# A change to a kernel

A Trainium2 kernel in raw Bass for eight cores. Each change is traced through the code before it is run; then its result is given, and at the end why.

## The inputs

From the reference program:

~~~python
D_MODEL = 2048
BATCH = 2
SEQ = 4096
DEPTH = 1
HEAD_DIM = 128
N_HEADS_DIL = 8
D_DIL = N_HEADS_DIL * HEAD_DIM
DIL_PATTERNS = ((128, 1), (512, 4), (2048, 16))
BLOCK = 128
N_GROUPS_SG = 4
SG_CHUNK = 128
SG_GROUP_DIM = 128
D_SG = N_GROUPS_SG * SG_GROUP_DIM
N_HEADS_MEM = 4
D_MEM_ATTN = N_HEADS_MEM * HEAD_DIM
N_MEM = 256
D_MIX = D_DIL + D_SG + D_MEM_ATTN
D_IN_PROJ = 3 * D_DIL + 2 * D_SG + D_MEM_ATTN
N_BUCKETS = 32
MAX_DISTANCE = 2048
D_FF = -(-(8 * D_MODEL) // (3 * 256)) * 256
DEEPNORM_ALPHA = (2 * DEPTH) ** 0.25
DEEPNORM_BETA = (8 * DEPTH) ** -0.25
LN_EPS = 1e-5
kernel_name = "hybrid_dilated_sgmlp_memxattn_deepnorm_block"
def setup_inputs(seed: int = 0) -> dict:
    key = jax.random.key(seed)
    ks = jax.random.split(key, 20)
    n = jax.random.normal
    f32 = jnp.float32
    return {
        "x": n(ks[0], (BATCH, SEQ, D_MODEL), f32),
        "mem": n(ks[1], (BATCH, N_MEM, D_MODEL), f32),
        "w_in": n(ks[2], (DEPTH, D_MODEL, D_IN_PROJ), f32) * D_MODEL ** -0.5,
        "rel_bias": n(ks[3], (N_BUCKETS, N_HEADS_DIL), f32) * 0.5,
        "sg_ln_g": 1.0 + 0.02 * n(ks[4], (DEPTH, D_SG), f32),
        "sg_ln_b": 0.02 * n(ks[5], (DEPTH, D_SG), f32),
        "w_spatial": n(ks[6], (DEPTH, N_GROUPS_SG, SG_CHUNK, SG_CHUNK), f32) * SG_CHUNK ** -0.5,
        "b_spatial": 1.0 + 0.02 * n(ks[7], (DEPTH, N_GROUPS_SG, SG_CHUNK), f32),
        "w_mem_kv": n(ks[8], (DEPTH, D_MODEL, 2 * D_MEM_ATTN), f32) * D_MODEL ** -0.5,
        "w_out": n(ks[9], (DEPTH, D_MIX, D_MODEL), f32) * (D_MIX ** -0.5 * DEEPNORM_BETA),
        "ln1_g": 1.0 + 0.02 * n(ks[10], (DEPTH, D_MODEL), f32),
        "ln1_b": 0.02 * n(ks[11], (DEPTH, D_MODEL), f32),
        "w_gate": n(ks[12], (DEPTH, D_MODEL, D_FF), f32) * D_MODEL ** -0.5,
        "w_up": n(ks[13], (DEPTH, D_MODEL, D_FF), f32) * D_MODEL ** -0.5,
        "w_down": n(ks[14], (DEPTH, D_FF, D_MODEL), f32) * (D_FF ** -0.5 * DEEPNORM_BETA),
        "ln2_g": 1.0 + 0.02 * n(ks[15], (DEPTH, D_MODEL), f32),
        "ln2_b": 0.02 * n(ks[16], (DEPTH, D_MODEL), f32),
    }
~~~

## The kernel

This version passes the check below. Parts that the changes do not touch are left out, as marked.

~~~python
import contextlib
import math
import numpy as np
import concourse.bass as bass
import concourse.mybir as mybir
from concourse.bass_utils import run_bass_kernel_spmd
F32 = mybir.dt.float32
BF16 = mybir.dt.bfloat16
AF = mybir.ActivationFunctionType
ALU = mybir.AluOpType
K = 1024
NF = 44
ALPHA = float(2.0 ** 0.25)
SCALE = float(128.0 ** -0.5)
LN_EPS = 1e-5
TZROW = 128 * 385 + 128
SBUF_BASE = 16512
GROW = 384
VOWN, VR1H, VR4H, V16A = 0, 1, 2, 3
NVST = 12
KS = [range(0, 1), range(1, 2)] + [range(2 * i, 2 * i + 2) for i in range(1, 7)] + [range(14, 15), range(15, 16)]
KG = [range(4 * i, 4 * i + 4) for i in range(4)]
KA = list(range(8, 16)) + list(range(7))
KB = KA + [7]
MEM_OF = {0: [0, 1], 1: [2], 2: [3], 3: [4], 4: [5], 5: [6], 6: [7], 7: []}
GU_ORDER = [(f, tb) for tb in range(2) for f in range(3)] + [(f, tb) for f in range(3, NF) for tb in range(2)]
DN_ORDER = ([(c, t) for c in range(6) for t in range(8)] + [(6, 0), (6, 1), (7, 0), (7, 1)]
            + [(c, t) for t in range(2, 8) for c in (6, 7)])
OWN_T = list(range(16, 24))
HALO_T = list(range(15, -1, -1))
NORM_AT = {1: 0, 3: 1, 6: 2, 8: 3, 11: 4, 13: 5, 15: 6, 18: 7}
V_ORDER = [(p, t) for p in range(4) for t in OWN_T] + [(p, t) for p in range(4) for t in HALO_T]
V_SEQ = {pt: n for n, pt in enumerate(V_ORDER)}
def head_units(h):
    units = [("r1", i) for i in range(4)] + [("r4", i) for i in range(4)] + [("r16", i) for i in range(4)]
    for j, i in enumerate(MEM_OF[h]):
        units.insert(6 + 4 * j, ("mem", i))
    return units
LAG = 2
SEQ = [(h,) + u for h in range(8) for u in head_units(h)]
def feed_plan(groups, n):
    left, pos, plan = len(groups), 0, []
    end = {g: i for i, g in enumerate(groups)}
    for i in range(2 * n):
        m = -(-left // max(2 * n - 1 - i, 1))
        plan.append((m, sorted((g for g, e in end.items() if pos <= e < pos + m), key=end.get)))
        pos, left = pos + m, left - m
    return [plan[2 * i:2 * i + 2] for i in range(n)]
def unit_buffers():
    st_n = pt_n = 0
    st_of, pt_of, st_prev, pt_prev, st_last, pt_last = {}, {}, {}, {}, {}, {}
    for h in range(8):
        for u in head_units(h):
            key = (h,) + u
            if u[0] != "mem":
                st_of[key] = st_n % 2
                st_prev[key] = st_last.get(st_n % 2)
                st_last[st_n % 2] = key
                st_n += 1
            slots = []
            for _ in range(2 if u[0] == "mem" else 1):
                slots.append(pt_n % 4)
                pt_n += 1
# ... lines 64 to 68 left out
def cols(t, start, step, n):
    return t[:, start:start + step * (n - 1) + 1:step]
def build_program():
    nc = bass.Bass("TRN2", target_bir_lowering=False)
    def din(name, shape):
        return nc.dram_tensor(name, shape, F32, kind="ExternalInput")
# ... lines 75 to 80 left out
    d_winqk = din("winqk", [8, 128, 16 * 256])
    d_winv = din("winv", [4, 128, 16 * 256])
    d_winsg = din("winsg", [4, 128, 16 * 256])
    d_wkv = din("wkv", [4, 128, 16 * 256])
    d_wout = din("wout", [4, 128, 16 * 512])
# ... lines 86 to 99 left out
    d_out = nc.dram_tensor("out", [1024, 2048], F32, kind="ExternalOutput")
    d_g = nc.dram_tensor("gtab", [1, 24 * GROW], F32)
    d_tz = nc.dram_tensor("tz", [1, 24 * TZROW], F32)
    d_vd = nc.dram_tensor("vd", [4, 3072 * 256], BF16)
    d_x1 = nc.dram_tensor("x1d", [1024, 2048], F32)
    d_wdb = nc.dram_tensor("wdb", [128, NF * 256], BF16)
    d_wob = nc.dram_tensor("wob", [4, 128, 16 * 512], BF16)
    def bcast_rows(handle, n):
        return bass.AP(handle, 0, [[0, 128], [1, n]])
    def piece(handle, i):
        return handle.ap()[i].rearrange("p (k c) -> p k c", c=256)
    def A(name, shape, dt, off):
        return nc.alloc_sbuf_tensor_at(name, shape, dt, offset=SBUF_BASE + int(off))
# ... lines 113 to 115 left out
    ocatT = A("ocatT", [128, 16, 1024], BF16, 96 * K)
    ring = [A(f"ring{i}", [128, 16, 256], BF16, (128 + 8 * i) * K) for i in range(4)]
    def headset(b, off):
        return dict(QT=A(f"QT{b}", [128, 1024], BF16, off), Q16=A(f"QS{b}", [128, 16, 64], BF16, off + 2 * K),
                    KN=A(f"KN{b}", [128, 1536], BF16, off + 4 * K), KH=A(f"KH{b}", [128, 16, 128], BF16, off + 7 * K),
                    KO=A(f"KO{b}", [128, 16, 64], BF16, off + 11 * K))
# ... lines 122 to 183 left out
    def sg_of(n):
        return (sge if n < 6 else sgt)[n % 2]
    def hT_ap(f, cs):
        return hTa[:, f, cs] if f < 32 else hTb[:, f - 32, cs]
    def Yc(c):
        return Y0[:, :, :] if c == 0 else Y1[:, c - 1, :, :] if c < 5 else Y5[:, :, :]
    def y_pieces(t):
        return ((Y1[:, :, t, :], 256, 4), (Y5[:, t:t + 1, :], 1280, 1), (Y0[:, t:t + 1, :], 0, 1),
                (Yr[t % 4][:, :].rearrange("p (c d) -> p c d", d=256), 1536, 2))
    def Yt(c, t):
        return Yc(c)[:, t, :] if c < 6 else Yr[t % 4][:, (c - 6) * 256:(c - 5) * 256]
    def xtile(k, t):
        if t < 16:
            return xTh[:, t // 4, k, (t % 4) * 128:(t % 4 + 1) * 128]
        return xTo[:, k, (t - 16) * 128:(t - 15) * 128]
# ... lines 199 to 202 left out
    def slots_of(n):
        h = SEQ[n][0]
        return plans[h][n - sum(len(head_units(x)) for x in range(h))]
    def unit_index(n):
        return n - sum(len(head_units(x)) for x in range(SEQ[n][0]))
    def head_ends(n):
        return n + 1 == len(SEQ) or SEQ[n + 1][0] != SEQ[n][0]
    def qk_names(h):
        own = [("q", h, 0), ("q", h, 1), ("ko", h, 0), ("ko", h, 1)]
        halo = [("kh", h, tb) for tb in ((3, 2, 1, 0) if h < 7 else (3, 0, 1, 2))]
        return halo + own if h == 7 else own + halo
    def by_dve(name):
        if name[0] == "v":
            return V_SEQ[name[1:]] % 2 == 0
        if name[0] == "km":
            return name[1] % 2 == 0
        if name[0] == "vm":
            return name[2] % 2 == 0
        return name[0] in ("ko", "kh") and name[2] in ((0,) if name[0] == "ko" else (3, 1))
    with contextlib.ExitStack() as st:
        psf = [st.enter_context(nc.psum_tensor(f"psf{i}", [128, 512], F32)) for i in range(8)]
        def sem(name):
            return st.enter_context(nc.semaphore(name))
        full = [sem(f"full{b}") for b in range(8)]
        free = [sem(f"free{b}") for b in range(8)]
        p0_in = [sem(f"p0_in{s}") for s in range(10)]
        ring_in = [sem(f"ring_in{i}") for i in range(4)]
        xth_in = [sem(f"xth_in{i}") for i in range(4)]
        c0_in, c1_in, c2_in, ln1g_in, ln1b_in, ln2_in = sem("c0_in"), sem("c1_in"), sem("c2_in"), sem("ln1g_in"), sem("ln1b_in"), sem("ln2_in")
        vg_in = [sem(f"vg_in{s}") for s in range(4)]
        mem_in, kvs_in = sem("mem_in"), [sem("kvs_in0"), sem("kvs_in1")]
        g_out, tz_out = sem("g_out"), sem("tz_out")
        vst_out = [sem(f"vst_out{i}") for i in range(NVST)]
        v1_in, v4_in, v16_in = sem("v1_in"), sem("v4_in"), sem("v16_in")
        t1_in, t4_in, t16_in = sem("t1_in"), sem("t4_in"), sem("t16_in")
        wo_in, wob_out = [sem(f"wo_in{c}") for c in range(4)], sem("wob_out")
        xc0_in, xr_in = sem("xc0_in"), [sem(f"xr_in{i}") for i in range(3)]
        x1_out = [sem(f"x1_out{t}") for t in range(8)]
        wdb_out, wd7_in = sem("wdb_out"), [sem(f"wd7_in{i}") for i in range(4)]
        gu_in, wd_in = [sem(f"gu_in{i}") for i in range(3)], [sem("wd_in0"), sem("wd_in1")]
        y_in, out_done = [sem(f"y_in{c}") for c in range(6)], sem("out_done")
        yr_in, yr_out = [sem(f"yr_in{i}") for i in range(4)], [sem(f"yr_out{i}") for i in range(4)]
        consts = sem("consts")
        sg_var, sg_std, vln_ready, mixed = sem("sg_var"), sem("sg_std"), sem("vln_ready"), sem("mixed")
        t16o_set = sem("t16o_set")
        u_ready, vg_ready = sem("u_ready"), sem("vg_ready")
        p_ready = [sem(f"p_ready{i}") for i in range(4)]
        rdm_ready, rden, normed = sem("rdm_ready"), sem("rden"), sem("normed")
        ln1_var, ln1_std, x1_piece, xb_piece = sem("ln1_var"), sem("ln1_std"), sem("x1_piece"), sem("xb_piece")
        ln2_var, ln2_std, y_piece = sem("ln2_var"), sem("ln2_std"), sem("y_piece")
        dve_step, act_step = sem("dve_step"), sem("act_step")
        PS = {}
        def bank(name):
            return psf[PS[name][0]]
        def wait_full(e, name):
            e.wait_ge(full[PS[name][0]], PS[name][1])
        def wait_free(e, name):
            e.wait_ge(free[PS[name][0]], PS[name][1])
        p_nth, p_n = {}, [0] * 4
        for h in range(8):
            for u in head_units(h):
                if u[0] != "mem":
                    s = pt_of[(h,) + u][0]
                    p_n[s] += 1
                    p_nth[(h,) + u] = p_n[s]
        with nc.Block() as block:
            @block.tensor
            def _(e):
                def begin(name):
                    n = len(PS)
                    PS[name] = (n % 8, n // 8 + 1)
                    if n >= 8:
                        e.wait_ge(free[n % 8], n // 8)
                    return psf[n % 8]
                GT = [(g, tb) for g in range(4) for tb in range(2)]
# ... lines 278 to 282 left out
                        if s % 5 < 4:
                            for k in KS[s]:
                                for g, tb in GT:
                                    e.matmul(bank(("u", half, g, tb))[:, :], lhsT=uw[:, k, g * 128:(g + 1) * 128],
                                             rhs=xTo[:, k, tb * 512:(tb + 1) * 512], start=(k == 8 * half), stop=False)
                        else:
                            for g, tb in GT:
                                for k in KS[s]:
                                    ins = e.matmul(bank(("u", half, g, tb))[:, :], lhsT=uw[:, k, g * 128:(g + 1) * 128],
                                                   rhs=xTo[:, k, tb * 512:(tb + 1) * 512], start=False, stop=(k == 8 * half + 7))
                                ins.then_inc(full[PS["u", half, g, tb][0]], 1)
                def vg_half(half):
                    for s in range(2):
                        e.wait_ge(vg_in[2 * half + s], 32)
                        for t in range(8):
                            ps = begin(("vg", half, t)) if s == 0 else bank(("vg", half, t))
                            for k in KG[2 * half + s]:
                                ins = e.matmul(ps[:, :], lhsT=xTo[:, k, t * 128:(t + 1) * 128], rhs=wsg[:, k, :],
                                               start=(k == 8 * half), stop=(k == 8 * half + 7))
                            if s == 1:
                                ins.then_inc(full[PS["vg", half, t][0]], 1)
                for half in range(2):
                    u_half(half)
                    vg_half(half)
                def group(name, lhs, rhs, width=512, n=16):
                    ps = begin(name)
                    for k in range(n):
                        ins = e.matmul(ps[:, 0:width], lhsT=lhs(k), rhs=rhs(k), start=(k == 0), stop=(k == n - 1))
                    ins.then_inc(full[PS[name][0]], 1)
                def v_group(p, t):
                    group(("v", p, t), lambda k: xtile(k, t), lambda k: ring[p][:, k, :], 256)
                def mix_group(i):
                    g, half = i // 2, i % 2
                    pv = begin(("mix", i))[:, :].rearrange("p (c i) -> p c i", i=128)
                    e.wait_ge(vln_ready, 4 * half + 4)
                    for ch in range(4):
                        ins = e.matmul(pv[:, ch, :], lhsT=vln[:, 4 * half + ch, g * 128:(g + 1) * 128], rhs=wsTm[:, g, :],
                                       start=True, stop=True)
                    ins.then_inc(full[PS["mix", i][0]], 1)
                for p in range(4):
                    e.wait_ge(ring_in[p], 16)
                    if p == 1:
                        e.wait_ge(consts, 3)
                        for r in range(3):
                            ps = begin(("rel", r))
                            e.matmul(ps[:, 0:384], lhsT=relrep[:, :, :].rearrange("p a h -> p (a h)"), rhs=ohs[:, r, :],
                                     start=True, stop=True).then_inc(full[PS["rel", r][0]], 1)
                    if p == 2:
                        e.wait_ge(consts, 4)
                    for j, t in enumerate(OWN_T):
                        v_group(p, t)
                        if p >= 2 and j % 2 == 1:
                            mix_group(2 * (j // 2) + (p - 2))
                def halo_values(p):
                    for t in HALO_T:
                        if p == 0 and t % 4 == 3:
                            e.wait_ge(xth_in[t // 4], 32)
                        v_group(p, t)
                def qm_groups(heads, slot, loads):
                    e.wait_ge(ring_in[slot], 16 * loads)
                    for h in heads:
                        for tb in range(2):
                            group(("qm", h, tb), lambda k: ring[slot][:, k, (h % 2) * 128:(h % 2 + 1) * 128],
                                  lambda k: xTo[:, k, tb * 512:(tb + 1) * 512])
                halo_values(0)
                halo_values(1)
                e.wait_ge(mem_in, 16)
                for h in range(4):
                    if h % 2 == 0:
                        e.wait_ge(kvs_in[h // 2], 16)
                    group(("km", h), lambda k: kvs[h // 2][:, k, (h % 2) * 128:(h % 2 + 1) * 128], lambda k: memTb[:, k, :], 256)
                halo_values(2)
                for pi in range(2):
                    e.wait_ge(kvs_in[pi], 32)
                    for mt in range(2):
                        group(("vm", pi, mt), lambda k: memTb[:, k, mt * 128:(mt + 1) * 128], lambda k: kvs[pi][:, k, :], 256)
                qm_groups((0, 1), 1, 2)
                halo_values(3)
                qm_groups((2, 3), 2, 2)
                def qk_feed(h):
                    e.wait_ge(ring_in[h % 2], 16 * (h // 2 + (2 if h % 2 == 0 else 3)))
                    sl = ring[h % 2]
                    for name in qk_names(h):
                        c0 = 0 if name[0] == "q" else 128
                        ps = begin(name)
                        for k in range(16):
                            rhs = xTh[:, name[2], k, :] if name[0] == "kh" else xTo[:, k, name[2] * 512:(name[2] + 1) * 512]
                            ins = e.matmul(ps[:, :], lhsT=sl[:, k, c0:c0 + 128], rhs=rhs, start=(k == 0), stop=(k == 15))
                            if k == 15:
                                ins.then_inc(full[PS[name][0]], 1)
                            yield
                def wo0_feed():
                    e.wait_ge(wo_in[0], 32)
                    e.wait_ge(mixed, 8)
                    wait_free(e, ("mn", 7))
                    for t, k in WO0:
                        ps = begin(("wo0", t)) if k == KA[0] else bank(("wo0", t))
                        stop = k == (6 if t >= 2 else 5)
                        if t == 2 and k == 6:
                            e.wait_ge(normed, 7)
                        ins = e.matmul(ps[:, :], lhsT=ocatT[:, k, t * 128:(t + 1) * 128], rhs=woc[0][:, k, :],
                                       start=(k == KA[0]), stop=stop)
                        if stop:
                            ins.then_inc(full[PS["wo0", t][0]], 1)
                        yield
                def scores(h, kind, i):
                    H = hs[h % 2]
                    QT, KN, Q16, KH, KO = H["QT"], H["KN"], H["Q16"], H["KH"], H["KO"]
                    if kind == "mem":
                        hm, tb = i // 2, i % 2
                        wait_free(e, ("qm", hm, tb))
                        if i == 0:
                            wait_free(e, ("km", 3))
# ... lines 396 to 503 left out
                def wo_mm(c, t, ps, j):
                    k = KB[j]
                    ins = e.matmul(ps[:, :], lhsT=ocatT[:, k, t * 128:(t + 1) * 128], rhs=woc[c][:, k, :],
                                   start=(j == 0), stop=(j == 15))
                    if j == 15:
                        ins.then_inc(full[PS["wo", t, c][0]], 1)
                def transposes(t):
                    e.wait_ge(xb_piece, 3 * t + 3)
                    for half in range(2):
                        pb = begin(("tr", t, half))[:, :].bitcast(BF16)
                        for kk in range(8):
                            k = half * 8 + kk
                            ins = e.transpose(out=pb[:, kk * 128:(kk + 1) * 128], in_=xb[t % 2][:, k * 128:(k + 1) * 128],
                                              identity=identb[:, :])
                        ins.then_inc(full[PS["tr", t, half][0]], 1)
                def wo_c0(t):
                    ps = begin(("wo0b", t))
                    if t < 2:
                        e.matmul(ps[:, :], lhsT=ocatT[:, 6, t * 128:(t + 1) * 128], rhs=woc[0][:, 6, :], start=True, stop=False)
                    e.matmul(ps[:, :], lhsT=ocatT[:, 7, t * 128:(t + 1) * 128], rhs=woc[0][:, 7, :],
                             start=(t >= 2), stop=True).then_inc(full[PS["wo0b", t][0]], 1)
# ... lines 525 to 549 left out
                for n, (f, tb) in enumerate(GU_ORDER):
# ... lines 551 to 555 left out
                    w = gu[f % 3]
                    group(("gate", f, tb), lambda k: w[:, k, 0:128], lambda k: x1T[:, k, tb * 512:(tb + 1) * 512])
                    if n == 1:
                        transposes(6)
                    group(("up", f, tb), lambda k: w[:, k, 128:256], lambda k: x1T[:, k, tb * 512:(tb + 1) * 512])
                    if n == 2:
                        transposes(7)
# ... lines 563 to 575 left out
            def _(e):
                steps = 0
                GT = [(g, tb) for g in range(4) for tb in range(2)]
                def u_ap(g, tb):
                    return uT[:, g, tb * 512:(tb + 1) * 512]
                for g, tb in GT:
                    name = ("u", 0, g, tb)
                    wait_full(e, name)
                    e.copy(out=u_ap(g, tb), in_=bank(name)[:, :]).then_inc(free[PS[name][0]], 1)
                for t in range(8):
                    name = ("vg", 0, t)
                    wait_full(e, name)
                    e.copy(out=vg[:, t, :], in_=bank(name)[:, :]).then_inc(free[PS[name][0]], 1)
                for g, tb in GT:
                    wait_free(e, ("u", 1, g, tb))
                    e.activation(out=u_ap(g, tb), in_=u_ap(g, tb), func=AF.Gelu_apprx_tanh).then_inc(u_ready, 1)
                for t in range(8):
                    wait_free(e, ("vg", 1, t))
                    e.activation(out=vg[:, t, :], in_=vg[:, t, :], func=AF.Gelu_apprx_tanh).then_inc(vg_ready, 1)
                def v_evac(p, t):
                    n = V_SEQ[p, t]
                    if n % 2 == 0:
                        return
                    name = ("v", p, t)
                    wait_full(e, name)
                    if n >= NVST:
                        e.wait_ge(vst_out[n % NVST], 16 * (n // NVST))
                    e.copy(out=vst[n % NVST][:, :], in_=bank(name)[:, 0:256]).then_inc(free[PS[name][0]], 1)
                for p in range(4):
                    for j, t in enumerate(OWN_T):
                        v_evac(p, t)
                        if 8 * p + j in NORM_AT:
                            c = NORM_AT[8 * p + j]
                            e.wait_ge(sg_var, c + 1)
                            e.sqrt(out=mv_b[:, c, 2:3], in_=mv_b[:, c, 2:3]).then_inc(sg_std, 1)
                def repeat_table(r, n):
                    e.dma_start(out=bass.AP(d_tz, r * TZROW, [[TZROW, n], [385, 128], [1, 384]]),
                                in_=bass.AP(d_g, r * GROW, [[GROW, n], [0, 128], [1, 384]])).then_inc(tz_out, 16)
                def qm_evacs(heads):
                    for h in heads:
                        for tb in range(2):
                            name = ("qm", h, tb)
                            wait_full(e, name)
                            e.mul(out=ocatT[:, 12 + h, tb * 512:(tb + 1) * 512], in_=bank(name)[:, :],
                                  mul=SCALE).then_inc(free[PS[name][0]], 1)
                for p in range(2):
                    for t in HALO_T:
                        v_evac(p, t)
                e.wait_ge(g_out, 16)
                repeat_table(0, 6)
                for h in (1, 3):
                    name = ("km", h)
                    wait_full(e, name)
                    e.copy(out=KmT[:, h, :], in_=bank(name)[:, 0:256]).then_inc(free[PS[name][0]], 1)
                for t in HALO_T:
                    v_evac(2, t)
                for pi in range(2):
                    name = ("vm", pi, 1)
                    wait_full(e, name)
                    e.copy(out=Vm[:, 1, pi * 256:(pi + 1) * 256], in_=bank(name)[:, 0:256]).then_inc(free[PS[name][0]], 1)
                qm_evacs((0, 1))
                for t in HALO_T:
                    v_evac(3, t)
                qm_evacs((2, 3))
                def qk_evac(name):
                    kind, h, tb = name
                    if kind != "q" and by_dve(name):
                        return
                    H = hs[h % 2]
                    ps = bank(name)
                    wait_full(e, name)
                    by_16 = ps[:, :].rearrange("p (i c) -> p c i", c=16)
                    if kind == "q":
                        e.mul(out=H["QT"][:, tb * 512:(tb + 1) * 512], in_=ps[:, :], mul=SCALE)
                        ins = e.mul(out=H["Q16"][:, :, 32 * tb:32 * tb + 32], in_=by_16, mul=SCALE)
                    elif kind == "ko":
                        e.copy(out=H["KN"][:, 512 + tb * 512:1024 + tb * 512], in_=ps[:, :])
                        ins = e.copy(out=H["KO"][:, :, 32 * tb:32 * tb + 32], in_=by_16)
                    else:
                        ins = e.copy(out=H["KH"][:, :, 32 * tb:32 * tb + 32], in_=by_16)
                    ins.then_inc(free[PS[name][0]], 1)
                def free_probabilities(key):
                    for was in pt_prev[key]:
                        if was is not None:
                            wait_full(e, ("mn", was[2]) if was[1] == "mem" else ("pv",) + was)
                def exps(h, kind, i):
                    key = (h, kind, i)
                    free_probabilities(key)
                    if kind == "mem":
                        for m in range(2):
                            name = ("ms", i, m)
                            wait_full(e, name)
                            e.activation(out=pTt[pt_of[key][m]][:, :], in_=bank(name)[:, :],
                                         func=AF.Exp).then_inc(free[PS[name][0]], 1)
                        return
                    s = pt_of[key][0]
                    if key == (0, "r1", 0):
                        for b in range(NVST):
                            e.wait_ge(vst_out[b], 16 * 8)
                    wait_free(e, ("S",) + key)
                    e.activation(out=pTt[s][:, :], in_=stt[st_of[key]][:, :], func=AF.Exp).then_inc(p_ready[s], 1)
                def weighted_evac(h, kind, i):
                    if kind == "mem":
                        wait_full(e, ("md", i))
                        if i >= 1:
                            wait_free(e, ("mn", i - 1))
                        e.activation(out=rdm[:, :], in_=bank(("md", i))[:, :], func=AF.Ln).then_inc(free[PS["md", i][0]], 1)
                        wait_free(e, ("md", i))
                        e.activation(out=rdm[:, :], in_=rdm[:, :], func=AF.Exp, scale=-1.0).then_inc(rdm_ready, 1)
                    elif kind == "r1" and i % 2 == 1:
                        name = ("pv", h, kind, i)
                        wait_full(e, name)
                        if h >= 1:
                            e.wait_ge(normed, h)
                        e.copy(out=acc[:, :, 256 * i:256 * i + 256],
                               in_=bank(name)[:, :].rearrange("p (a q) -> p a q", a=2)).then_inc(free[PS[name][0]], 1)
                def finish(n, steps):
                    h = SEQ[n][0]
                    weighted_evac(*SEQ[n])
                    if head_ends(n):
                        wait_free(e, ("pv", h, "r16", 3))
                        e.activation(out=acc[:, 1, :], in_=acc[:, 1, :], func=AF.Ln).then_inc(act_step, 1)
                        steps += 1
                        e.wait_ge(act_step, steps)
                        e.activation(out=acc[:, 1, :], in_=acc[:, 1, :], func=AF.Exp, scale=-1.0).then_inc(rden, 1)
                    return steps
                for name in qk_names(0):
                    qk_evac(name)
                for n, u in enumerate(SEQ):
                    exps(*u)
                    if n == 2:
                        repeat_table(6, 18)
                    for s in range(2):
                        if u[0] < 7:
                            for g in slots_of(n)[s][1]:
                                qk_evac(qk_names(u[0] + 1)[g])
                        if s == 0 and n >= LAG:
                            steps = finish(n - LAG, steps)
                for n in range(len(SEQ) - LAG, len(SEQ)):
                    steps = finish(n, steps)
                def ln1_copies(t):
                    if t >= 2:
                        wait_full(e, ("tr", t - 2, 1))
                    for i, (cs, src) in enumerate(((slice(0, 512), xc0[:, t, :]), (slice(512, 1280), xr[t % 3][:, 0:768]),
                                                   (slice(1280, 2048), xr[t % 3][:, 768:1536]))):
                        e.wait_ge(x1_piece, 3 * t + i + 1)
                        e.copy(out=xb[t % 2][:, cs], in_=src).then_inc(xb_piece, 1)
                def transposed(t):
                    for half in range(2):
                        name = ("tr", t, half)
                        wait_full(e, name)
                        e.copy(out=x1T[:, half * 8:half * 8 + 8, t * 128:(t + 1) * 128],
                               in_=bank(name)[:, :].bitcast(BF16).rearrange("p (k d) -> p k d", d=128)).then_inc(free[PS[name][0]], 1)
                for t in range(8):
                    if t >= 1:
                        ln1_copies(t - 1)
                    e.wait_ge(ln1_var, t + 1)
                    e.sqrt(out=mv_c[:, t, 2:3], in_=mv_c[:, t, 2:3]).then_inc(ln1_std, 1)
                    if t >= 2:
                        transposed(t - 2)
                for n, (f, tb) in enumerate(GU_ORDER):
                    name = ("gate", f, tb)
# ... lines 738 to 752 left out
            def _(e):
# ... lines 754 to 769 left out
                def v_evac(p, t):
                    n = V_SEQ[p, t]
                    if n % 2 == 1:
                        return
                    name = ("v", p, t)
                    wait_full(e, name)
                    if n >= NVST:
                        e.wait_ge(vst_out[n % NVST], 16 * (n // NVST))
                    e.tensor_copy(out=vst[n % NVST][:, :], in_=bank(name)[:, 0:256]).then_inc(free[PS[name][0]], 1)
# ... lines 779 to 849 left out
                def qk_evac(name):
                    kind, h, tb = name
                    if kind == "q" or not by_dve(name):
                        return
                    H = hs[h % 2]
                    ps = bank(name)
                    wait_full(e, name)
                    by_16 = ps[:, :].rearrange("p (i c) -> p c i", c=16)
                    if kind == "ko":
                        e.tensor_copy(out=H["KN"][:, 512 + tb * 512:1024 + tb * 512], in_=ps[:, :])
                        ins = e.tensor_copy(out=H["KO"][:, :, 32 * tb:32 * tb + 32], in_=by_16)
                    else:
                        if tb == 3:
                            e.tensor_copy(out=H["KN"][:, 0:512], in_=ps[:, :])
                        ins = e.tensor_copy(out=H["KH"][:, :, 32 * tb:32 * tb + 32], in_=by_16)
                    ins.then_inc(free[PS[name][0]], 1)
                def add_bias(h, kind, i):
# ... lines 867 to 892 left out
                    else:
                        T = T1 if kind == "r1" else T4
# ... lines 895 to 931 left out
                def head_norm(h):
                    e.wait_ge(rden, h + 1)
                    e.tensor_tensor(out=ocatT[:, h, :], in0=acc[:, 0, :], in1=acc[:, 1, :], op=ALU.mult).then_inc(normed, 1)
                def wo0_evac(t):
                    name = ("wo0", t)
                    wait_full(e, name)
                    if t == 0:
                        e.wait_ge(xc0_in, 16)
                    e.scalar_tensor_tensor(out=xc0[:, t, :], in0=xc0[:, t, :], scalar=ALPHA, in1=bank(name)[:, :],
                                           op0=ALU.mult, op1=ALU.add).then_inc(free[PS[name][0]], 1)
# ... lines 942 to 959 left out
                def wo0b_evac(t):
                    name = ("wo0b", t)
                    wait_full(e, name)
                    wait_free(e, ("wo0", t))
                    e.tensor_tensor(out=xc0[:, t, :], in0=bank(name)[:, :], in1=xc0[:, t, :],
                                    op=ALU.add).then_inc(free[PS[name][0]], 1)
                    wait_free(e, name)
                    e.bn_stats(out=stats_c[:, t, 0, :], in_=xc0[:, t, :])
                def wo_evac(t, c):
                    name = ("wo", t, c)
                    wait_full(e, name)
                    if c == 1:
                        e.wait_ge(xr_in[t % 3], 16 * (t // 3 + 1))
                    ap = xr[t % 3][:, (c - 1) * 512:c * 512]
                    e.scalar_tensor_tensor(out=ap, in0=ap, scalar=ALPHA, in1=bank(name)[:, :], op0=ALU.mult,
                                           op1=ALU.add).then_inc(free[PS[name][0]], 1)
                    wait_free(e, name)
                    return e.bn_stats(out=stats_c[:, t, c, :], in_=ap)
# ... lines 978 to 1044 left out
                                           op1=ALU.add).then_inc(free[PS[name][0]], 1)
                    wait_free(e, name)
                    ins = e.bn_stats(out=stats_d[:, t, c, :], in_=ap)
                    if c == 7:
                        ins.then_inc(dve_step, 1)
                        steps += 1
                        e.wait_ge(dve_step, steps)
                        e.bn_aggr(out=mv_d[:, t, 0:2], in_=stats_d[:, t, :, :].rearrange("p c s -> p (c s)")).then_inc(dve_step, 1)
                        steps += 1
                        e.wait_ge(dve_step, steps)
                        e.tensor_scalar_add(out=mv_d[:, t, 2:3], in0=mv_d[:, t, 1:2], scalar1=LN_EPS).then_inc(ln2_var, 1)
                        steps = ln2_norm(t, steps)
            @block.gpsimd
            def _(e):
                def cast(out, in_):
                    return e.dma_start(out=out, in_=in_, max_dma_last_dim=4096)
                xTo_v = d_xTo.ap().rearrange("p (k t) -> p k t", t=1024)
                winu_v = d_winu.ap().rearrange("p (k c) -> p k c", c=512)
                for half in range(2):
                    for s in range(5 * half, 5 * half + 5):
                        ks = slice(KS[s][0], KS[s][-1] + 1)
                        cast(uw[:, ks, :], winu_v[:, ks, :]).then_inc(p0_in[s], 16)
                        cast(xTo[:, ks, :], xTo_v[:, ks, :]).then_inc(p0_in[s], 16)
                    for s in range(2 * half, 2 * half + 2):
                        ks = slice(KG[s][0], KG[s][-1] + 1)
                        for pi in range(2):
                            cast(wsg[:, ks, pi * 256:(pi + 1) * 256], piece(d_winsg, pi)[:, ks, :]).then_inc(vg_in[s], 16)
                wait_full(e, ("u", 0, 3, 1))
                cast(ring[0][:, :, :], piece(d_winv, 0)).then_inc(ring_in[0], 16)
                wait_full(e, ("vg", 0, 7))
                cast(ring[2][:, :, :], piece(d_winv, 2)).then_inc(ring_in[2], 16)
                wait_full(e, ("u", 1, 3, 1))
                cast(ring[1][:, :, :], piece(d_winv, 1)).then_inc(ring_in[1], 16)
                def load_xTh(tb):
                    v = d_xTh.ap()[tb].rearrange("p (k t) -> p k t", t=512)
                    for i in range(2):
                        cast(xTh[:, tb, 8 * i:8 * i + 8, :], v[:, 8 * i:8 * i + 8, :]).then_inc(xth_in[tb], 16)
                load_xTh(3)
                wait_full(e, ("vg", 1, 7))
                cast(ring[3][:, :, :], piece(d_winv, 3)).then_inc(ring_in[3], 16)
                for tb in (2, 1):
                    load_xTh(tb)
                wait_free(e, ("rel", 2))
                e.wait_ge(g_out, 16)
                load_xTh(0)
                e.wait_ge(vln_ready, 8)
                wait_full(e, ("mix", 7))
                cast(memTb[:, :, :], d_memT.ap().rearrange("p (k m) -> p k m", m=256)).then_inc(mem_in, 16)
                cast(kvs[0][:, :, :], piece(d_wkv, 0)).then_inc(kvs_in[0], 16)
                cast(kvs[1][:, :, :], piece(d_wkv, 1)).then_inc(kvs_in[1], 16)
                wait_full(e, ("v", 0, 0))
                cast(ring[0][:, :, :], piece(d_winqk, 0)).then_inc(ring_in[0], 16)
                wait_full(e, ("v", 1, 0))
                cast(ring[1][:, :, :], piece(d_winsg, 2)).then_inc(ring_in[1], 16)
                wait_full(e, ("km", 3))
                cast(kvs[0][:, :, :], piece(d_wkv, 2)).then_inc(kvs_in[0], 16)
                cast(kvs[1][:, :, :], piece(d_wkv, 3)).then_inc(kvs_in[1], 16)
                wait_full(e, ("v", 2, 0))
                cast(ring[2][:, :, :], piece(d_winsg, 3)).then_inc(ring_in[2], 16)
                wait_full(e, ("qm", 1, 1))
                cast(ring[1][:, :, :], piece(d_winqk, 1)).then_inc(ring_in[1], 16)
                for h in range(6):
                    wait_full(e, qk_names(h)[-1])
                    cast(ring[h % 2][:, :, :], piece(d_winqk, h + 2)).then_inc(ring_in[h % 2], 16)
                    if 1 <= h < 5:
                        e.wait_ge(v16_in, 48 * (h + 1))
                        cast(d_wob.ap()[h - 1], d_wout.ap()[h - 1]).then_inc(wob_out, 16)
                for c in range(4):
                    wait_full(e, ("kh", 7, c) if c < 3 else qk_names(7)[-1])
                    if c == 0:
                        e.wait_ge(wob_out, 64)
                    v = d_wob.ap()[c].rearrange("p (k c) -> p k c", c=512)
                    for i in range(2):
                        e.dma_start(out=woc[c][:, 8 * i:8 * i + 8, :], in_=v[:, 8 * i:8 * i + 8, :]).then_inc(wo_in[c], 16)
                def load_gu(f):
                    cast(gu[f % 3][:, :, :], piece(d_wgu, f)).then_inc(gu_in[f % 3], 16)
                e.wait_ge(normed, 8)
                load_gu(0)
                load_gu(1)
                e.wait_ge(x1_out[5], 16 * 2)
                e.wait_ge(xb_piece, 18)
                load_gu(2)
                def load_wd(c):
                    v = d_wd.ap()[c].rearrange("p (k c) -> p k c", c=256)
                    for i in range(4):
                        cast(wdb[c % 2][:, 11 * i:11 * i + 11, :], v[:, 11 * i:11 * i + 11, :]).then_inc(wd_in[c % 2], 16)
                for f in range(NF - 3):
                    wait_full(e, ("up", f, 1))
                    load_gu(f + 3)
                    if f in (8, 16):
# ... lines 1135 to 1139 left out
                for c in range(2, 8):
# ... lines 1141 to 1143 left out
                    if c == 4:
                        cast(d_wdb.ap(), d_wd.ap()[7]).then_inc(wdb_out, 16)
                e.wait_ge(wdb_out, 16)
                for i in range(4):
# ... lines 1148 to 1150 left out
            def _(e):
# ... lines 1152 to 1161 left out
                wait_free(e, ("rel", 2))
                e.dma_start(out=bass.AP(d_g, 0, [[3 * GROW, 8], [GROW, 3], [1, GROW]]), in_=gsb[0:8, :, :]).then_inc(g_out, 16)
                for n, (p, t) in enumerate(V_ORDER):
                    wait_free(e, ("v", p, t))
                    e.dma_start(out=bass.AP(d_vd, (p * 3072 + 128 * t) * 256, [[256, 128], [1, 256]]),
                                in_=vst[n % NVST][:, :]).then_inc(vst_out[n % NVST], 16)
                def vsrc(h, tok, dims):
                    return bass.AP(d_vd, ((h // 2) * 3072 + tok) * 256 + (h % 2) * 128, dims)
                def load_V1(h):
                    e.dma_start(out=T1[:, :], in_=bass.AP(d_tz, (3 * h) * TZROW + 127, [[384, 128], [1, 256]])).then_inc(t1_in, 16)
                    e.dma_start(out=Vt[:, 0:9, :], in_=vsrc(h, 1920, [[256, 128], [128 * 256, 9], [1, 128]])).then_inc(v1_in, 16)
                def load_V4(h):
                    e.dma_start(out=T4[:, :], in_=bass.AP(d_tz, (3 * h + 1) * TZROW + 127, [[384, 128], [1, 256]])).then_inc(t4_in, 16)
                    for m in range(3):
                        e.dma_start(out=Vt[:, 9 + 4 * m:13 + 4 * m, :],
                                    in_=vsrc(h, 1536 + 512 * m, [[4 * 256, 128], [256, 4], [1, 128]])).then_inc(v4_in, 16)
                def load_V16(h):
                    off = (3 * h + 2) * TZROW + 127
                    e.dma_start(out=T16h[:, :], in_=bass.AP(d_tz, off + 128, [[384, 128], [1, 64]])).then_inc(t16_in, 16)
                    e.dma_start(out=T16o[0:64, 0:64], in_=bass.AP(d_tz, off, [[384, 64], [1, 64]])).then_inc(t16_in, 16)
                    e.dma_start(out=T16o[64:128, 64:128], in_=bass.AP(d_tz, off, [[384, 64], [1, 64]])).then_inc(t16_in, 16)
                    e.dma_start(out=Vt[:, 21:37, :], in_=vsrc(h, 0, [[16 * 256, 128], [256, 16], [1, 128]])).then_inc(v16_in, 16)
                    for ci in range(2):
                        e.dma_start(out=Vt[64 * ci:64 * ci + 64, 37:45, :],
                                    in_=vsrc(h, 2048 + ci, [[16 * 256, 64], [2 * 256, 8], [1, 128]])).then_inc(v16_in, 16)
                for b in range(NVST):
                    e.wait_ge(vst_out[b], 16 * 8)
                e.wait_ge(tz_out, 16)
                e.wait_ge(mixed, 8)
                wait_full(e, ("vm", 1, 1))
                load_V1(0)
                load_V4(0)
                e.wait_ge(t16o_set, 1)
                load_V16(0)
                for h in range(7):
                    if h == 6:
                        wait_full(e, ("kh", 7, 3))
                        e.dma_start(out=xc0[:, :, :],
                                    in_=d_xo.ap().rearrange("(t p) c -> p t c", p=128)[:, :, 0:512]).then_inc(xc0_in, 16)
                    wait_full(e, ("pv", h, "r1", 3))
                    if h == 1:
                        e.wait_ge(tz_out, 32)
                    load_V1(h + 1)
                    wait_full(e, ("pv", h, "r4", 3))
                    load_V4(h + 1)
                    wait_full(e, ("pv", h, "r16", 3))
                    load_V16(h + 1)
                def load_xr(t):
                    e.dma_start(out=xr[t % 3][:, :], in_=d_xo.ap()[t * 128:(t + 1) * 128, 512:2048]).then_inc(xr_in[t % 3], 16)
                wait_full(e, ("S", 6, "r16", 3))
                load_xr(0)
                load_xr(1)
                e.wait_ge(normed, 8)
                e.dma_start(out=ln1g[:, :], in_=bcast_rows(d_ln1g, 2048)).then_inc(ln1g_in, 16)
                e.dma_start(out=ln1b[:, :], in_=bcast_rows(d_ln1b, 2048)).then_inc(ln1b_in, 16)
                load_xr(2)
                for t in range(8):
                    e.wait_ge(x1_piece, 3 * t + 3)
                    e.dma_start(out=d_x1.ap()[t * 128:(t + 1) * 128, 0:512], in_=xc0[:, t, :]).then_inc(x1_out[t], 16)
                    e.dma_start(out=d_x1.ap()[t * 128:(t + 1) * 128, 512:2048], in_=xr[t % 3][:, :]).then_inc(x1_out[t], 16)
                    if t + 3 < 8:
                        e.wait_ge(xb_piece, 3 * t + 3)
                        e.wait_ge(x1_out[t], 32)
                        load_xr(t + 3)
                x1_v = d_x1.ap().rearrange("(t p) c -> p t c", p=128)
                for t in range(8):
                    e.wait_ge(x1_out[t], 32)
                wait_full(e, ("wo", 7, 3))
                e.dma_start(out=Y0[:, :, :], in_=x1_v[:, :, 0:256]).then_inc(y_in[0], 16)
                wait_full(e, ("up", NF - 1, 1))
                for c in range(1, 6):
                    e.dma_start(out=Yc(c), in_=x1_v[:, :, c * 256:(c + 1) * 256]).then_inc(y_in[c], 16)
                wait_free(e, ("up", NF - 1, 1))
                def load_Yr(t):
                    e.dma_start(out=Yr[t % 4][:, :], in_=d_x1.ap()[t * 128:(t + 1) * 128, 1536:2048]).then_inc(yr_in[t % 4], 16)
# ... lines 1237 to 1255 left out
def _tile_k(w):
    kd, c = w.shape
    return np.ascontiguousarray(w.reshape(kd // 128, 128, c).transpose(1, 0, 2)).reshape(128, (kd // 128) * c)
def _t5_bucket(dist):
    d = np.maximum(dist, 1).astype(np.float32)
    large = 16 + (np.log(d / np.float32(16)) / np.float32(math.log(2048 / 16)) * np.float32(16)).astype(np.int32)
    large = np.minimum(large, 31)
    return np.where(dist < 16, dist, large)
_NC_CACHE = {}
# ... lines 1265 to 1334 left out
~~~

## The check

Each version is built for the chip and then run in the instruction-level simulator with its race detector on. The run must end, and the outputs must be finite and agree with the reference within bounds. A version can fail by a data race, a semaphore race, a deadlock, NaN or inf, wrong values, a read of memory that it has not written, or a refusal by the build. The simulator fills memory that was never written with NaN and refuses most reads of bytes that still belong to an earlier tile.

## Change 1, to the kernel above

~~~diff
--- before.py
+++ after.py
@@ -30,6 +30,7 @@
 HALO_T = list(range(15, -1, -1))
 NORM_AT = {1: 0, 3: 1, 6: 2, 8: 3, 11: 4, 13: 5, 15: 6, 18: 7}
 V_ORDER = [(p, t) for p in range(4) for t in OWN_T] + [(p, t) for p in range(4) for t in HALO_T]
+VRING = [0, 2, 1, 3]
 V_SEQ = {pt: n for n, pt in enumerate(V_ORDER)}
 def head_units(h):
     units = [("r1", i) for i in range(4)] + [("r4", i) for i in range(4)] + [("r16", i) for i in range(4)]
@@ -232,6 +233,7 @@
         vg_in = [sem(f"vg_in{s}") for s in range(4)]
         mem_in, kvs_in = sem("mem_in"), [sem("kvs_in0"), sem("kvs_in1")]
         g_out, tz_out = sem("g_out"), sem("tz_out")
+        tz2_out = sem("tz2_out")
         vst_out = [sem(f"vst_out{i}") for i in range(NVST)]
         v1_in, v4_in, v16_in = sem("v1_in"), sem("v4_in"), sem("v16_in")
         t1_in, t4_in, t16_in = sem("t1_in"), sem("t4_in"), sem("t16_in")
@@ -310,7 +312,7 @@
                         ins = e.matmul(ps[:, 0:width], lhsT=lhs(k), rhs=rhs(k), start=(k == 0), stop=(k == n - 1))
                     ins.then_inc(full[PS[name][0]], 1)
                 def v_group(p, t):
-                    group(("v", p, t), lambda k: xtile(k, t), lambda k: ring[p][:, k, :], 256)
+                    group(("v", p, t), lambda k: xtile(k, t), lambda k: ring[VRING[p]][:, k, :], 256)
                 def mix_group(i):
                     g, half = i // 2, i % 2
                     pv = begin(("mix", i))[:, :].rearrange("p (c i) -> p c i", i=128)
@@ -320,7 +322,7 @@
                                        start=True, stop=True)
                     ins.then_inc(full[PS["mix", i][0]], 1)
                 for p in range(4):
-                    e.wait_ge(ring_in[p], 16)
+                    e.wait_ge(ring_in[VRING[p]], 16)
                     if p == 1:
                         e.wait_ge(consts, 3)
                         for r in range(3):
@@ -356,9 +358,9 @@
                     e.wait_ge(kvs_in[pi], 32)
                     for mt in range(2):
                         group(("vm", pi, mt), lambda k: memTb[:, k, mt * 128:(mt + 1) * 128], lambda k: kvs[pi][:, k, :], 256)
-                qm_groups((0, 1), 1, 2)
+                qm_groups((0, 1), 2, 2)
                 halo_values(3)
-                qm_groups((2, 3), 2, 2)
+                qm_groups((2, 3), 1, 2)
                 def qk_feed(h):
                     e.wait_ge(ring_in[h % 2], 16 * (h // 2 + (2 if h % 2 == 0 else 3)))
                     sl = ring[h % 2]
@@ -608,9 +610,9 @@
                             c = NORM_AT[8 * p + j]
                             e.wait_ge(sg_var, c + 1)
                             e.sqrt(out=mv_b[:, c, 2:3], in_=mv_b[:, c, 2:3]).then_inc(sg_std, 1)
-                def repeat_table(r, n):
+                def repeat_table(r, n, done):
                     e.dma_start(out=bass.AP(d_tz, r * TZROW, [[TZROW, n], [385, 128], [1, 384]]),
-                                in_=bass.AP(d_g, r * GROW, [[GROW, n], [0, 128], [1, 384]])).then_inc(tz_out, 16)
+                                in_=bass.AP(d_g, r * GROW, [[GROW, n], [0, 128], [1, 384]])).then_inc(done, 16)
                 def qm_evacs(heads):
                     for h in heads:
                         for tb in range(2):
@@ -621,8 +623,9 @@
                 for p in range(2):
                     for t in HALO_T:
                         v_evac(p, t)
-                e.wait_ge(g_out, 16)
-                repeat_table(0, 6)
+                        if (p, t) == (1, 9):
+                            e.wait_ge(g_out, 16)
+                            repeat_table(0, 6, tz_out)
                 for h in (1, 3):
                     name = ("km", h)
                     wait_full(e, name)
@@ -634,6 +637,7 @@
                     wait_full(e, name)
                     e.copy(out=Vm[:, 1, pi * 256:(pi + 1) * 256], in_=bank(name)[:, 0:256]).then_inc(free[PS[name][0]], 1)
                 qm_evacs((0, 1))
+                repeat_table(6, 18, tz2_out)
                 for t in HALO_T:
                     v_evac(3, t)
                 qm_evacs((2, 3))
@@ -703,8 +707,6 @@
                     qk_evac(name)
                 for n, u in enumerate(SEQ):
                     exps(*u)
-                    if n == 2:
-                        repeat_table(6, 18)
                     for s in range(2):
                         if u[0] < 7:
                             for g in slots_of(n)[s][1]:
@@ -1072,9 +1074,9 @@
                 wait_full(e, ("u", 0, 3, 1))
                 cast(ring[0][:, :, :], piece(d_winv, 0)).then_inc(ring_in[0], 16)
                 wait_full(e, ("vg", 0, 7))
-                cast(ring[2][:, :, :], piece(d_winv, 2)).then_inc(ring_in[2], 16)
+                cast(ring[2][:, :, :], piece(d_winv, 1)).then_inc(ring_in[2], 16)
                 wait_full(e, ("u", 1, 3, 1))
-                cast(ring[1][:, :, :], piece(d_winv, 1)).then_inc(ring_in[1], 16)
+                cast(ring[1][:, :, :], piece(d_winv, 2)).then_inc(ring_in[1], 16)
                 def load_xTh(tb):
                     v = d_xTh.ap()[tb].rearrange("p (k t) -> p k t", t=512)
                     for i in range(2):
@@ -1095,13 +1097,13 @@
                 wait_full(e, ("v", 0, 0))
                 cast(ring[0][:, :, :], piece(d_winqk, 0)).then_inc(ring_in[0], 16)
                 wait_full(e, ("v", 1, 0))
-                cast(ring[1][:, :, :], piece(d_winsg, 2)).then_inc(ring_in[1], 16)
+                cast(ring[2][:, :, :], piece(d_winsg, 2)).then_inc(ring_in[2], 16)
                 wait_full(e, ("km", 3))
                 cast(kvs[0][:, :, :], piece(d_wkv, 2)).then_inc(kvs_in[0], 16)
                 cast(kvs[1][:, :, :], piece(d_wkv, 3)).then_inc(kvs_in[1], 16)
                 wait_full(e, ("v", 2, 0))
-                cast(ring[2][:, :, :], piece(d_winsg, 3)).then_inc(ring_in[2], 16)
-                wait_full(e, ("qm", 1, 1))
+                cast(ring[1][:, :, :], piece(d_winsg, 3)).then_inc(ring_in[1], 16)
+                wait_full(e, ("qm", 3, 1))
                 cast(ring[1][:, :, :], piece(d_winqk, 1)).then_inc(ring_in[1], 16)
                 for h in range(6):
                     wait_full(e, qk_names(h)[-1])
@@ -1200,7 +1202,7 @@
                                     in_=d_xo.ap().rearrange("(t p) c -> p t c", p=128)[:, :, 0:512]).then_inc(xc0_in, 16)
                     wait_full(e, ("pv", h, "r1", 3))
                     if h == 1:
-                        e.wait_ge(tz_out, 32)
+                        e.wait_ge(tz2_out, 16)
                     load_V1(h + 1)
                     wait_full(e, ("pv", h, "r4", 3))
                     load_V4(h + 1)
~~~

### Trace

1. Hunks in order.
 - `VRING = [0, 2, 1, 3]`: a module-level map from value piece to ring slot.
 - `tz2_out`: one new semaphore.
 - `v_group` reads `ring[VRING[p]]`; the own-token loop waits on `ring_in[VRING[p]]`.
 - `qm_groups((0, 1), 2, 2)` and `qm_groups((2, 3), 1, 2)`: slots 1 and 2 exchanged.
 - `repeat_table` takes its semaphore as `done`.
 - The first table repeat moves to after `v_evac(1, 9)` on the Activation queue; it touches `d_g`, `d_tz`, `g_out`, `tz_out`.
 - The second repeat goes from SEQ trip n == 2 to after `qm_evacs((0, 1))`, and increments `tz2_out`.
 - Pool: `ring[2]` gets winv 1 and `ring[1]` winv 2; later `ring[2]` gets winsg 2 and `ring[1]` winsg 3; winqk 1 waits on `("qm", 3, 1)`.
 - SP: the h == 1 wait becomes `e.wait_ge(tz2_out, 16)`.

2. First contents of the slots. Pool issues winv 0 to ring[0], winv 1 to ring[2], winv 2 to ring[1], winv 3 to ring[3]. PE for p = 0, 1, 2, 3 waits on ring_in[0], [2], [1], [3] at 16 and reads the same slots. Piece and slot agree for every p. Each slot keeps its old release wait (`("vg", 0, 7)` for slot 2, `("u", 1, 3, 1)` for slot 1), so whatever occupied those bytes is released as before.

3. Second content of slot 2. Does winsg 2 overwrite winv 1 while it is still read? Pool runs `wait_full(e, ("v", 1, 0))` and then casts into ring[2]. V_ORDER for p = 1 is tiles 16..23, then 15..0, so (1, 0) is the last reader, and `group` attaches the increment to the last matmul. The Trainium skill's TensorE page says matmuls start and complete in program order, so all earlier reads are over. ring_in[2] goes 16 to 32. PE later waits `16 * loads` = 32 on slot 2 for heads 0 and 1, whose weights are piece 2: column block `h % 2` is 0 and 1. Correct data.

4. Second and third content of slot 1. Pool waits `("v", 2, 0)`, the last reader of winv 2, then writes winsg 3; ring_in[1] = 32. PE runs halo_values(3), then waits ring_in[1] >= 32 and uses heads 2 and 3 from piece 3. Only then may winqk 1 come: `wait_full(e, ("qm", 3, 1))` follows the last group of `qm_groups((2, 3), 1, 2)`. With the old name (1, 1) the slot would have been overwritten; the changed line closes that. ring_in[1] = 48, and qk_feed(1) waits 16 * (0 + 3) = 48. For h = 3 the wait is 16 * 4 = 64, met by piece 3, loaded at trip h = 1. Counts hold. qk_feed(0) waits ring_in[0] at 32: winv 0 plus winqk 0, untouched.

5. Can the later Pool wait lock? Pool order: v(1,0), winsg 2; km 3, kvs loads; v(2,0), winsg 3; qm(3,1), winqk 1; then `qk_names(0)[-1]`. PE order: halo 0, halo 1, km, halo 2, vm, qm 0–1, halo 3, qm 2–3, then the later feeds. km needs mem_in and kvs_in at 16, issued before Pool's v(0,0) wait. vm needs kvs_in at 32, issued after km 3, which precedes it on PE. qm 0–1 needs winsg 2, issued even before the km wait. qm 2–3 needs winsg 3, released by v(2,0), which precedes it. Head 0's QK needs only ring[0]. No ring of waits forms on these lines.

6. Could another tile live over slot 2 or 1? The address lines between `headset` and `sg_of` are left out. What is printed: slot 2's last read was qm 2–3 and is now qm 0–1, earlier on PE, so any reuse ordered behind the old last read is behind the new one. Slot 1 still holds QK pieces in the attention phase until head 7's QK matmuls are over, so nothing else can occupy it there before then. Early ends are also unaffected: slot 2 is already held by a value piece when winsg 2 arrives.

7. First repeat on the Activation queue. At (1, 9), n = 48 + 6 = 54, even, so `v_evac` returns at once and the code goes on to `e.wait_ge(g_out, 16)`. The preceding evacuation there is n = 53, tile (1, 10). Does waiting for g_out there starve its producer? SP issues g_out after `wait_free(e, ("rel", 2))`. Pool waits `g_out` before `load_xTh(0)`, and PE waits xth_in[0] at 32 for v(0, 3). So v(1, 10) being full already implies g_out >= 16: the wait is met on arrival. The Vector lines that free the rel banks are left out, but that implication does not need them. The condition `(p, t) == (1, 9)` is met exactly once, within `range(2)`.

8. Data of the first repeat. The g_out DMA writes 8 × 3 × 384 = 24 rows of 384, all of `d_g`. The repeat reads rows 0–5 and writes d_tz rows 0–5; row 5's last element is 127 * 385 + 383 = 49278 inside TZROW = 49408. Nothing reads d_tz before SP's `e.wait_ge(tz_out, 16)`, now met by one DMA's full 16. The Trainium skill's DMA page says only the full 16 means that the data has landed; with one DMA per semaphore no mixing of partial counts is possible.

9. Second repeat. It sits after `qm_evacs((0, 1))`, later on the same queue than the g_out wait, so its source is ordered. It writes rows 6–23, disjoint from rows 0–5. Readers: load_V1(0) and load_V1(1), with the V4 and V16 loads, use rows 0–5. A T1 read ends at 127 + 127 * 384 + 255 = 49150 and T16h at 49086, both within their row, so no overlap with row 6. load_V1(2) in SP trip h = 1 reads row 6, behind `tz2_out` >= 16; rows 7, 8 and all later ones follow on the same issuing engine. h = 0's pass never reaches row 6. Is the SP wait satisfiable? The increment needs only Activation to get past qm_evacs((0, 1)), long before any `("pv", 1, "r1", 3)`. The closing line is the SP wait.

10. Removal at n == 2. The block took no wait with it, and `exps` there continues straight to the feed slots. Both calls of `repeat_table` that existed now pass three arguments. No printed wait on tz_out asks for 32 any longer; the first SP lines and its tail are left out, so a use of tz_out there cannot be excluded by sight.

11. New semaphore. The printed semaphores add up to 133, now 134; the Trainium skill gives 256 per NeuronCore, and the reserve is not tight here. Operands, shapes and banks of every instruction are as they were.

12. Weighing. No fault was found. The riskiest access is the winqk 1 cast into ring[1] after the exchanged mem-query piece, closed by `wait_full(e, ("qm", 3, 1))`; next is the row 6 read, closed by `e.wait_ge(tz2_out, 16)`. The forecast is that the version passes, with the residue in left-out lines.

Verdict before the run: it passes the check (chance of passing: 94 in 100).

### Result

The version passed the check. It also gave the right result on a Trainium2 chip.

## Why change 1 passed

A near version failed with a semaphore race:

~~~text
SemaphoreRace: SP (I-15511) waits for semaphore $148 tz_out >= 16, which can be met by Activation (I-12026) (incremented it to 16) and also by Activation (I-12082) (incremented it to 32): on hardware the wait may pass after either.
~~~

From that version to this one:

~~~diff
--- before.py
+++ after.py
@@ -234,4 +234,5 @@
         mem_in, kvs_in = sem("mem_in"), [sem("kvs_in0"), sem("kvs_in1")]
         g_out, tz_out = sem("g_out"), sem("tz_out")
+        tz2_out = sem("tz2_out")
         vst_out = [sem(f"vst_out{i}") for i in range(NVST)]
         v1_in, v4_in, v16_in = sem("v1_in"), sem("v4_in"), sem("v16_in")
@@ -610,7 +611,7 @@
                             e.wait_ge(sg_var, c + 1)
                             e.sqrt(out=mv_b[:, c, 2:3], in_=mv_b[:, c, 2:3]).then_inc(sg_std, 1)
-                def repeat_table(r, n):
+                def repeat_table(r, n, done):
                     e.dma_start(out=bass.AP(d_tz, r * TZROW, [[TZROW, n], [385, 128], [1, 384]]),
-                                in_=bass.AP(d_g, r * GROW, [[GROW, n], [0, 128], [1, 384]])).then_inc(tz_out, 16)
+                                in_=bass.AP(d_g, r * GROW, [[GROW, n], [0, 128], [1, 384]])).then_inc(done, 16)
                 def qm_evacs(heads):
                     for h in heads:
@@ -625,5 +626,5 @@
                         if (p, t) == (1, 9):
                             e.wait_ge(g_out, 16)
-                            repeat_table(0, 6)
+                            repeat_table(0, 6, tz_out)
                 for h in (1, 3):
                     name = ("km", h)
@@ -637,5 +638,5 @@
                     e.copy(out=Vm[:, 1, pi * 256:(pi + 1) * 256], in_=bank(name)[:, 0:256]).then_inc(free[PS[name][0]], 1)
                 qm_evacs((0, 1))
-                repeat_table(6, 18)
+                repeat_table(6, 18, tz2_out)
                 for t in HALO_T:
                     v_evac(3, t)
@@ -1202,5 +1203,5 @@
                     wait_full(e, ("pv", h, "r1", 3))
                     if h == 1:
-                        e.wait_ge(tz_out, 32)
+                        e.wait_ge(tz2_out, 16)
                     load_V1(h + 1)
                     wait_full(e, ("pv", h, "r4", 3))
~~~

The easiest place to break is the table repeat moved up to just after `qm_evacs((0, 1))`. In the original it was issued at `if n == 2:`, after `exps` had waited for freed score banks. Those banks likely needed `T1`, which SP loads only after `e.wait_ge(tz_out, 16)`; the lines of `add_bias` that would show this are left out. In the new place nothing orders the second repeat after that SP wait or after the first repeat's increments.

The near version has the same early `repeat_table(6, 18)`, but it still increments `tz_out`. The message names the pair: SP I-15511 waits for `tz_out >= 16`, which Activation I-12026 (to 16) and I-12082 (to 32) can both meet.

The version here passes `tz2_out`, so `tz_out` has one DMA and SP's h == 1 wait is `e.wait_ge(tz2_out, 16)`. Rows 0–5 are guarded by the first wait, rows 6–23 by the second.

The rule comes from the message and from the skill's DMA page: two DMAs in flight on one semaphore can fill each other's count. If the instruction carries outer dims 6 and 18, that page's k would be 6 and 9, and the early increments 10 + 7 = 17 already exceed 16 (not run).

The ring exchange holds through `wait_full(e, ("qm", 3, 1))`.

The trace in hindsight. Step 8 decided it: "with one DMA per semaphore no mixing of partial counts is possible"; step 9 added the row split. The trace did not spell out that the early repeat had lost its old ordering behind SP's first wait and is not ordered after the first repeat's increments either, which is what the new semaphore cures.

Step 11 is false in "Operands, shapes and banks of every instruction are as they were": the value matmuls now read `ring[VRING[p]]`, and the mem-query groups and several casts use exchanged slots. The repeats keep their operands: both only moved, and the second increments another semaphore. Its count of 133, then 134, recounts correctly, as do 54, 49278, 49408, 49150 and 49086.

Steps 2, 6, 7 and 10 touched left-out lines. The pass settles step 10's doubt over a hidden `tz_out` use and step 6's over slot reuse, for this program.

To carry over. When a DMA is moved earlier on its queue, check whether its old position was what kept its increment after another engine's wait on the same semaphore; if so, and if nothing orders it after the increments which that wait counts either, the wait can be met by either DMA, and a semaphore of its own, with the later wait following it, is a cure, as here.
